# Extra float32r warm-up matmuls on the tensor engine at kernel start, over a zeroed stretch of the hidden-activation buffer

A Trainium2 kernel in raw Bass, reviewed for correctness before it was run.

## The reference

~~~python
import jax, jax.numpy as jnp
from jax import lax
import numpy as np
D_MODEL = 2048
BATCH = 1
SEQ = 256
DEPTH = 1
DEC_BATCH = 8
DEC_SEQ = 4
PAST_LEN = 2048
PAGE_SIZE = 128
RET_HEADS = 4
RET_DK = 256
RET_DV = 512
RET_CHUNK = 128
ROPE_BASE = 10000.0
RET_QK = RET_HEADS * RET_DK
RET_V = RET_HEADS * RET_DV
RWKV_HEADS = 16
RWKV_N = 64
RWKV_W = RWKV_HEADS * RWKV_N
DECAY_LORA = 64
AAA_LORA = 64
GATE_LORA = 160
SHIFT_W = 3 * RWKV_W + DECAY_LORA + AAA_LORA + GATE_LORA
D_FF = 5632
NORM_EPS = 1e-6
GN_EPS_RET = 1e-6
GN_EPS_RWKV = 64e-5
PROJ_W = 2 * RET_QK + 2 * RET_V + SHIFT_W + 2 * D_MODEL
Z_SPLITS = (RET_QK, 2 * RET_QK, 2 * RET_QK + RET_V, 2 * RET_QK + 2 * RET_V,
            2 * RET_QK + 2 * RET_V + SHIFT_W, 2 * RET_QK + 2 * RET_V + SHIFT_W + D_MODEL)
S_SPLITS = (RWKV_W, 2 * RWKV_W, 3 * RWKV_W, 3 * RWKV_W + DECAY_LORA, 3 * RWKV_W + DECAY_LORA + AAA_LORA)
kernel_name = "retention_rwkv7_gated_macaron_step"
def rms_norm(x, g):
    xf = x.astype(jnp.float32)
    y = xf * lax.rsqrt(jnp.mean(xf * xf, axis=-1, keepdims=True) + NORM_EPS)
    return (y * g.astype(jnp.float32)).astype(x.dtype)
def swiglu(x, w_gu, w_down):
    gate, up = jnp.split(x @ w_gu, 2, axis=-1)
    return (jax.nn.silu(gate) * up) @ w_down
def rotary(x, pos):
    half = x.shape[-1] // 2
    inv = 1.0 / (ROPE_BASE ** jnp.linspace(0.0, 1.0, half, dtype=jnp.float32))
    ang = pos[:, None] * inv[None, :]
    cos = jnp.cos(ang)[None, :, None, :]
    sin = jnp.sin(ang)[None, :, None, :]
    x1 = x[..., 0::2]
    x2 = x[..., 1::2]
    return jnp.stack([x1 * cos - x2 * sin, x1 * sin + x2 * cos], axis=-1).reshape(x.shape)
def retention_log_decay():
    return jnp.log(1.0 - 2.0 ** (-5.0 - jnp.arange(RET_HEADS, dtype=jnp.float32)))
def retention_chunk(S, q, k, v, log_g):
    C = q.shape[1]
    idx = jnp.arange(C, dtype=jnp.float32)
    rel = idx[:, None] - idx[None, :]
    mask = jnp.where(rel[None] >= 0, jnp.exp(log_g[:, None, None] * jnp.maximum(rel, 0.0)[None]), 0.0)
    scores = jnp.einsum('bihd,bjhd->bhij', q, k) * mask[None]
    inner = jnp.einsum('bhij,bjhe->bihe', scores, v)
    q_dec = jnp.exp(log_g[None, :] * (idx[:, None] + 1.0))
    cross = jnp.einsum('bihd,bhde->bihe', q, S) * q_dec[None, :, :, None]
    k_dec = jnp.exp(log_g[None, :] * (C - 1.0 - idx[:, None]))
    S_new = (jnp.exp(log_g * C)[None, :, None, None] * S
             + jnp.einsum('bjhd,bjhe->bhde', k * k_dec[None, :, :, None], v))
    return S_new, inner + cross
def retention(q, k, v, S0):
    B, T, H, _ = q.shape
    C = RET_CHUNK if T % RET_CHUNK == 0 else T
    n = T // C
    log_g = retention_log_decay()
    def to_chunks(t):
        return jnp.moveaxis(t.astype(jnp.float32).reshape(B, n, C, H, t.shape[-1]), 1, 0)
    def step(S, inp):
        qc, kc, vc = inp
        return retention_chunk(S, qc, kc, vc, log_g)
    S, o = lax.scan(step, S0.astype(jnp.float32), (to_chunks(q), to_chunks(k), to_chunks(v)))
    return S, jnp.moveaxis(o, 0, 1).reshape(B, T, H, v.shape[-1])
def retention_branch(zq, zk, zv, zg, pos, S0):
    B, T, _ = zq.shape
    q = rotary(zq.reshape(B, T, RET_HEADS, RET_DK).astype(jnp.float32), pos)
    k = rotary(zk.reshape(B, T, RET_HEADS, RET_DK).astype(jnp.float32), pos) * (RET_DK ** -0.5)
    v = zv.reshape(B, T, RET_HEADS, RET_DV)
    S, o = retention(q, k, v, S0)
    o = o * lax.rsqrt(jnp.mean(o * o, axis=-1, keepdims=True) + GN_EPS_RET)
    o = o.reshape(B, T, RET_V) * jax.nn.silu(zg.astype(jnp.float32))
    return S, o.astype(zq.dtype)
def rwkv7_recurrence(S0, r, w, k, v, a, b):
    def step(S, inp):
        rt, wt, kt, vt, at, bt = inp
        sa = jnp.einsum('bhvk,bhk->bhv', S, at)
        S = S * wt[:, :, None, :] + sa[..., None] * bt[:, :, None, :] + vt[..., None] * kt[:, :, None, :]
        return S, jnp.einsum('bhvk,bhk->bhv', S, rt)
    xs = tuple(jnp.moveaxis(t.astype(jnp.float32), 1, 0) for t in (r, w, k, v, a, b))
    S, y = lax.scan(step, S0.astype(jnp.float32), xs)
    return S, jnp.moveaxis(y, 0, 1)
def rwkv7_branch(zs, shift0, S0, p):
    B, T, _ = zs.shape
    f32 = jnp.float32
    zs_prev = jnp.concatenate([shift0[:, None, :].astype(zs.dtype), zs[:, :-1]], axis=1)
    xs = zs + (zs_prev - zs) * p['rwkv_mu']
    xr, xk, xv, xw, xa, xg = jnp.split(xs, S_SPLITS, axis=-1)
    def heads(t):
        return t.reshape(B, T, RWKV_HEADS, RWKV_N)
    w_log = -jax.nn.softplus(-(p['rwkv_w0'] + jnp.tanh(xw) @ p['rwkv_w_up']).astype(f32)) - 0.5
    decay = jnp.exp(-jnp.exp(w_log))
    a_rate = jax.nn.sigmoid((p['rwkv_a0'] + xa @ p['rwkv_a_up']).astype(f32))
    g = (jax.nn.sigmoid(xg) @ p['rwkv_g_up']).astype(f32)
    k = xk.astype(f32)
    kk = heads(k * p['rwkv_k_k'].astype(f32))
    kk = kk * lax.rsqrt(jnp.maximum(jnp.sum(kk * kk, axis=-1, keepdims=True), 1e-24))
    k = heads(k * (1.0 + (a_rate - 1.0) * p['rwkv_k_a'].astype(f32)))
    r = heads(xr.astype(f32))
    v = heads(xv.astype(f32))
    S, y = rwkv7_recurrence(S0, r, heads(decay), k, v, -kk, kk * heads(a_rate))
    mean = jnp.mean(y, axis=-1, keepdims=True)
    var = jnp.mean(jnp.square(y - mean), axis=-1, keepdims=True)
    y = ((y - mean) * lax.rsqrt(var + GN_EPS_RWKV)).reshape(B, T, RWKV_W)
    y = y * p['rwkv_ln_w'].astype(f32) + p['rwkv_ln_b'].astype(f32)
    bonus = jnp.sum(r * k * p['rwkv_r_k'].astype(f32), axis=-1, keepdims=True) * v
    y = (y + bonus.reshape(B, T, RWKV_W)) * g
    return S, y.astype(zs.dtype), zs[:, -1]
def decoder_layer(x, pos, ret_S0, rwkv_S0, shift0, p):
    x = x + 0.5 * swiglu(rms_norm(x, p['norm_ffn1']), p['ffn1_w_gu'], p['ffn1_w_down'])
    h = rms_norm(x, p['norm_mix'])
    z = h @ p['w_in']
    zq, zk, zv, zg, zs, zgr, zgw = jnp.split(z, Z_SPLITS, axis=-1)
    ret_S, o_ret = retention_branch(zq, zk, zv, zg, pos, ret_S0)
    rwkv_S, o_rwkv, shift = rwkv7_branch(zs, shift0, rwkv_S0, p)
    merged = (jax.nn.sigmoid(zgr) * (o_ret @ p['w_ret_o'])
              + jax.nn.sigmoid(zgw) * (o_rwkv @ p['w_rwkv_o']))
    x = x + merged @ p['w_out']
    x = x + 0.5 * swiglu(rms_norm(x, p['norm_ffn2']), p['ffn2_w_gu'], p['ffn2_w_down'])
    return x, ret_S, rwkv_S, shift
def run_trunk(x, pos, ret0, rwkv0, shift0, layer_params, norm_final):
    ret_out, rwkv_out, shift_out = [], [], []
    for l in range(DEPTH):
        p = {name: arr[l] for name, arr in layer_params.items()}
        x, rS, wS, sh = decoder_layer(x, pos, ret0[l], rwkv0[l], shift0[l], p)
        ret_out.append(rS)
        rwkv_out.append(wS)
        shift_out.append(sh)
    return rms_norm(x, norm_final), jnp.stack(ret_out), jnp.stack(rwkv_out), jnp.stack(shift_out)
def setup_inputs(seed: int = 0) -> dict:
    key = jax.random.key(seed)
    ks = jax.random.split(key, 32)
    f32 = jnp.float32
    L = DEPTH
    D = D_MODEL
    def nrm(k, shape, s):
        return jax.random.normal(k, shape, f32) * s
    return {
        "x_prompt": nrm(ks[0], (BATCH, SEQ, D), 1.0),
        "x_sample": nrm(ks[1], (DEC_BATCH, DEC_SEQ, D), 1.0),
        "state_ret": nrm(ks[2], (L, DEC_BATCH, RET_HEADS, RET_DK, RET_DV), 0.3),
        "state_rwkv": nrm(ks[3], (L, DEC_BATCH, RWKV_HEADS, RWKV_N, RWKV_N), 0.3),
        "state_shift": nrm(ks[4], (L, DEC_BATCH, SHIFT_W), 1.0),
        "norm_ffn1": 1.0 + nrm(ks[5], (L, D), 0.05),
        "ffn1_w_gu": nrm(ks[6], (L, D, 2 * D_FF), D ** -0.5),
        "ffn1_w_down": nrm(ks[7], (L, D_FF, D), D_FF ** -0.5),
        "norm_mix": 1.0 + nrm(ks[8], (L, D), 0.05),
        "w_in": nrm(ks[9], (L, D, PROJ_W), D ** -0.5),
        "w_ret_o": nrm(ks[10], (L, RET_V, D), RET_V ** -0.5),
        "rwkv_mu": jax.random.uniform(ks[11], (L, SHIFT_W), f32),
        "rwkv_w0": jax.random.uniform(ks[12], (L, RWKV_W), f32, -4.0, 0.0),
        "rwkv_w_up": nrm(ks[13], (L, DECAY_LORA, RWKV_W), 0.5 * DECAY_LORA ** -0.5),
        "rwkv_a0": nrm(ks[14], (L, RWKV_W), 0.5),
        "rwkv_a_up": nrm(ks[15], (L, AAA_LORA, RWKV_W), AAA_LORA ** -0.5),
        "rwkv_g_up": nrm(ks[16], (L, GATE_LORA, RWKV_W), GATE_LORA ** -0.5),
        "rwkv_k_k": 0.85 + nrm(ks[17], (L, RWKV_W), 0.05),
        "rwkv_k_a": 1.0 + nrm(ks[18], (L, RWKV_W), 0.05),
        "rwkv_r_k": nrm(ks[19], (L, RWKV_HEADS, RWKV_N), 0.1),
        "rwkv_ln_w": 1.0 + nrm(ks[20], (L, RWKV_W), 0.05),
        "rwkv_ln_b": nrm(ks[21], (L, RWKV_W), 0.01),
        "w_rwkv_o": nrm(ks[22], (L, RWKV_W, D), RWKV_W ** -0.5),
        "w_out": nrm(ks[23], (L, D, D), D ** -0.5),
        "norm_ffn2": 1.0 + nrm(ks[24], (L, D), 0.05),
        "ffn2_w_gu": nrm(ks[25], (L, D, 2 * D_FF), D ** -0.5),
        "ffn2_w_down": nrm(ks[26], (L, D_FF, D), D_FF ** -0.5),
        "norm_final": 1.0 + nrm(ks[27], (D,), 0.05),
    }
def reference(x_prompt, x_sample, state_ret, state_rwkv, state_shift,
              norm_ffn1, ffn1_w_gu, ffn1_w_down, norm_mix, w_in, w_ret_o,
              rwkv_mu, rwkv_w0, rwkv_w_up, rwkv_a0, rwkv_a_up, rwkv_g_up,
              rwkv_k_k, rwkv_k_a, rwkv_r_k, rwkv_ln_w, rwkv_ln_b, w_rwkv_o, w_out,
              norm_ffn2, ffn2_w_gu, ffn2_w_down, norm_final):
    layer_params = {
        'norm_ffn1': norm_ffn1, 'ffn1_w_gu': ffn1_w_gu, 'ffn1_w_down': ffn1_w_down,
        'norm_mix': norm_mix, 'w_in': w_in, 'w_ret_o': w_ret_o,
        'rwkv_mu': rwkv_mu, 'rwkv_w0': rwkv_w0, 'rwkv_w_up': rwkv_w_up,
        'rwkv_a0': rwkv_a0, 'rwkv_a_up': rwkv_a_up, 'rwkv_g_up': rwkv_g_up,
        'rwkv_k_k': rwkv_k_k, 'rwkv_k_a': rwkv_k_a, 'rwkv_r_k': rwkv_r_k,
        'rwkv_ln_w': rwkv_ln_w, 'rwkv_ln_b': rwkv_ln_b, 'w_rwkv_o': w_rwkv_o,
        'w_out': w_out, 'norm_ffn2': norm_ffn2, 'ffn2_w_gu': ffn2_w_gu, 'ffn2_w_down': ffn2_w_down,
    }
    Bp, Tp, _ = x_prompt.shape
    Bs, Ts, _ = x_sample.shape
    pos_p = jnp.arange(Tp, dtype=jnp.float32)
    ret0_p = jnp.zeros((DEPTH, Bp, RET_HEADS, RET_DK, RET_DV), jnp.float32)
    rwkv0_p = jnp.zeros((DEPTH, Bp, RWKV_HEADS, RWKV_N, RWKV_N), jnp.float32)
    shift0_p = jnp.zeros((DEPTH, Bp, SHIFT_W), x_prompt.dtype)
    y_prompt, ret_p, rwkv_p, shift_p = run_trunk(x_prompt, pos_p, ret0_p, rwkv0_p, shift0_p,
                                                 layer_params, norm_final)
    pos_s = PAST_LEN + jnp.arange(Ts, dtype=jnp.float32)
    y_sample, ret_s, rwkv_s, shift_s = run_trunk(x_sample, pos_s, state_ret, state_rwkv, state_shift,
                                                 layer_params, norm_final)
    return (y_prompt, y_sample, ret_p, rwkv_p, shift_p, ret_s, rwkv_s, shift_s)
_drawn_inputs = setup_inputs
def setup_inputs(seed=0):
    import zlib
    import numpy as np
    out = dict(_drawn_inputs(seed))
    spreads = {}
    factors = {'rwkv_ln_w': 4.606, 'rwkv_ln_b': 25.687, 'norm_ffn2': 3.068}
    for name, (base, spread) in spreads.items():
        noise = np.random.default_rng([zlib.crc32(name.encode()), seed]).standard_normal(out[name].shape)
        drawn = base * np.exp(spread * noise) if base else spread * noise
        out[name] = __import__('jax').numpy.asarray(drawn.astype(out[name].dtype))
    for name, factor in factors.items():
        out[name] = (out[name] * factor).astype(out[name].dtype)
    return out
~~~

## The kernel before

This version passed the check below.

Parts that the change does not touch are left out, as marked.

~~~python
from contextlib import ExitStack
import numpy as np
import concourse.bass as bass
from concourse import mybir
F32, F32R = mybir.dt.float32, mybir.dt.float32r
ALU, ACT = mybir.AluOpType, mybir.ActivationFunctionType
P = 128
D = 2048
KT = D // P
FF = 5632
HALF = FF // 2
HT = HALF // P
SEQ, SB, ST = 256, 8, 4
NS = SB * ST
T = SEQ + NS
RH, DK, DV = 4, 256, 512
VT = DV // P
RW = 1024
PAIRS = RW // P
N = 64
CH = 64
BLK = 2048
EPS = 1e-6
GN_EPS = 64e-5
KAPPA = float(np.exp(np.float32(-0.5)))
GATE1 = 160 - P
PP = 3 * P + 8
C_W0, C_A0, C_KK, C_KA, C_RK, C_LNW, C_LNB, C_OKA = (3 * P + n for n in range(8))
SHP = 3 * SB + 3
RC = 384 + NS + SB * NS + 11 + NS
C_QD = 384 + NS
C_KD = C_QD + SB * NS
C_KA0, C_KB0, C_KS, C_V1, C_V2, C_K1, C_K2 = (C_KD + n for n in (2, 4, 6, 7, 8, 9, 10))
C_FOLD = C_KD + 11
LEVELS = (2, 4, 8, 16, 32)
NB = 9
SLOTS = 4
LOADS, MIX_LOADS = 2, 10
IDLE = 10
MIX_BLOCKS, MIX_PAIRS = 18, 10
GATE_PAIRS = 2 * D // (2 * P)
GATE_BLOCKS = 2 * GATE_PAIRS
PARTS = 16
LOW_AT = (3, 10)
FIRST_MIX = (2, 5, 8, 11, 14)
RET_PE = ("turned", "scores", "cross0", "kv_s00", "kv_s01", "o_prompt", "kv0", "kv1", "cross1", "kv_s10", "kv_s11", "o_turned",
          "norm")
RET_ACT = ("v_out", "k_out", "v_s_out", "k_s_out", "o_s0", "o_prompt_out", "state0", "state1", "squared", "root")
RET_DVE = ("gathered", "q_owned", "masked", "v_parts", "k_owned", "o_s_added", "o_sample_back", "summed", "done")
EACH_PE = ("lora", "kk_sum", "bonus", "turned", "prods", "prods_s")
EACH_ACT = ("up_high", "square", "gates", "exps", "root", "rk_high", "turned_s", "turned_out")
EACH_DVE = ("up_low", "square_low", "summed", "kk_max", "rk", "rk_low", "abk", "bonus", "masked", "masked_s")
RW_PE = tuple(f"{n}{q}" for q in range(2) for n in EACH_PE) + ("x1", "nv") + tuple(
    f"{w}{s}" for s in LEVELS for w in ("y", "d")) + (
    "gh", "upd0", "u_s", "u1", "upd1", "u2", "upd2", "u_s_turned", "u3", "upd3", "upd_s", "out", "out_s", "mean", "var")
RW_ACT = tuple(f"{n}0" for n in EACH_ACT) + ("eye",) + tuple(f"{n}1" for n in EACH_ACT) + ("nv_out",) + tuple(f"y_out{s}" for s in LEVELS) + (
    "h_out", "us_out", "y_out", "y_high", "y_square", "y_root")
RW_DVE = tuple(f"{n}{q}" for q in range(2) for n in EACH_DVE) + ("x1", "xt1") + tuple(
    f"{x}{s}" for s in LEVELS[:-1] for x in ("xm", "x")) + (f"x{LEVELS[-1]}",) + (
    "u0", "s1", "u1", "s2", "u2", "s3", "u_s", "u3", "s4", "s_add", "s_s", "y", "y_low", "centred", "y_square_low", "done")
RW_POOL = ("lm1", "lm2", "lm4", "v_own") + tuple(f"lm{s}" for s in LEVELS[2:]) + ("u_own",)
RET_GAPS = (("turned", 2.0), ("scores", 3.2), ("kv_s0", 0.8), ("kv_s1", 2.2), ("kv_s2", 2.2), ("kv1", 6.9),
            ("kv_s3", 0.8), ("kv_s4", 2.1), ("kv_s5", 1.3), ("o_turned", 1.7), ("summed", 1.4), ("norm", 0.6))
EACH_GAPS = (("lora", 2.8), ("kk_sum", 3.6), ("kk_root", 4.2), ("kk_exps", 1.6), ("kk_bonus", 1.5), ("turned", 1.7))
RW_GAPS = (("prods_s0", 2.1), ("prods_s1", 4), ("x1", 2.2), ("y2", 0.9), ("d2", 0.9), ("y4", 0.9), ("d4", 0.9), ("y8", 0.9),
           ("d8", 0.9), ("y16", 0.9), ("d16", 0.9), ("y32", 0.9), ("d32", 0.6), ("gh", 1.2), ("upd0", 0.5), ("u1", 0.6), ("upd1", 0.8),
           ("u2", 0.6), ("upd2", 0.8), ("u3", 0.6), ("upd3", 0.6), ("upd_s", 1.2), ("out", 1.8), ("mean", 2.9), ("var", 1))
def each(q):
    return tuple((f"rw_{n}{q}", w) for n, w in EACH_GAPS) + (("rw_" + RW_GAPS[q][0], RW_GAPS[q][1]),)
GAPS = tuple(("ret_" + n, w) for n, w in RET_GAPS) + each(0) + each(1) + tuple(("rw_" + n, w) for n, w in RW_GAPS[2:])
def parts(blocks):
    total, seen, out = sum(w for _, w in GAPS), 0, {}
    for name, w in GAPS:
        first = round(PARTS * blocks * seen / total)
        seen += w
        out[name] = range(first, round(PARTS * blocks * seen / total))
    return out
def last_block(j):
    return 2 * j + 1 if j < 8 else 8 + j
def build(nc, d):
    with ExitStack() as ctx:
        place = [-(-nc.sbuf_base // 32) * 32]
        def sb(name, shape, dt=F32, at=None):
            size = int(np.prod(shape[1:])) * 4
            offset = place[0] if at is None else at
            if at is None:
                place[0] += -(-size // 32) * 32
            return nc.alloc_sbuf_tensor_at("sb_" + name, list(shape), dt, offset=offset)
        def sem(name):
            return ctx.enter_context(nc.semaphore(name))
        psum = ctx.enter_context(nc.psum_tensor("psum", [P, 8, 512], F32))
        raw = sb("raw", [P, 2, BLK])
        w_hi = sb("w_hi", [P, 2, BLK], F32R)
        w_lo = sb("w_lo", [P, 2, BLK], F32R)
        h_hi = sb("h_hi", [P, KT, T], F32R)
        h_lo = sb("h_lo", [P, KT, T], F32R)
        mean_w = sb("mean_w", [P, P])
        head_w = sb("head_w", [P, P], F32R)
        ident = sb("ident", [P, P])
        gains = sb("gains", [P, 4, KT])
        eps_c = sb("eps_c", [P, 2])
        first_root = sb("first_root", [P, 1])
        arena = place[0]
        x = sb("x", [P, KT, T])
        g_hi = sb("g_hi", [P, HT, T], F32R)
        g_lo = sb("g_lo", [P, HT, T], F32R)
        gate = sb("gate", [P, 2, T])
        prod = sb("prod", [P, 2, T])
        sq = sb("sq", [P, 2, T])
        sum_sq = sb("sum_sq", [P, 2, T])
        scale = sb("scale", [P, T])
        xg_at = place[0]
        xg_hi = sb("xg_hi", [P, KT, T], F32R)
        xg_lo = sb("xg_lo", [P, KT, T], F32R)
        first_sq = sb("first_sq", [P, KT, T], at=xg_at)
        ffn_end = place[0]
        place[0] = arena
        o_ret = sb("o_ret", [P, RH * VT, T])
        o_rw = sb("o_rw", [P, PAIRS, T])
        mix = place[0]
        zs_at = place[0]
        zs = sb("zs", [P, 3, 2, 1 + SEQ + SB * (ST + 1)])
        qk_at = place[0]
        qk = sb("qk", [P, 4, T])
        vg = sb("vg", [P, 2, VT, T])
# ... lines 126 to 332 left out
        DOWN = HT * P // 2
# ... lines 334 to 380 left out
            sp.dma_start(raw[:, 0, 0:BLK // 2], first[:, 0:BLK // 2]).then_inc(half_landed, 16)
            sp.dma_start(raw[:, 0, BLK // 2:], first[:, BLK // 2:]).then_inc(raw_landed[0], 16)
            load_x(1)
            load(0, 1, d["gu1"][0, 0, 1])
            load_x(2)
            load_x(3)
            feed(0, d["gu1"], d["down1"])
            run(lora_ph, 1, d["w_lora"], [BLK, BLK])
            run(mix_ph, RH, d["w_mix"], [BLK] * MIX_BLOCKS)
            def store_gate(j):
                sp.wait_ge(gate_z_made, j + 1)
                sp.dma_start(d["gates"][j // PAIRS, j % PAIRS // 2, j % 2], gate_z[:, j % 2, :, :]).then_inc(gate_z_sent[j % 2], 16)
            for n in range(GATE_BLOCKS):
                load(0, gates_ph[0] + n, d["w_gates"][n])
                if n >= 5 and n % 2:
                    store_gate((n - 5) // 2)
            for j in range(2):
                load(0, ret_o_ph[0] + j, d["w_ro"][0, j])
                store_gate(GATE_PAIRS - 2 + j)
            for j in range(2, 4):
                load(0, ret_o_ph[0] + j, d["w_ro"][0, j])
            mixing_over(sp)
            def load_gate(i, j, n):
                wait(sp, gate_used, i * 2 + (n * PAIRS + j - 1))
                sp.dma_start(gate_m[:, j, :, :], d["gates"][n, i, j]).then_inc(gate_back[j], 16)
            def ret_o(i):
                for j in range(4):
                    if not is_first(i):
                        load(i * 4, ret_o_ph[0] + j, d["w_ro"][i, j])
                    if j % 2 == 0:
                        load_gate(i, j // 2, 0)
            loop(sp, PAIRS // 2, ret_o)
            def rw_o(i):
                for j in range(2):
                    load(i * 2, rw_o_ph[0] + j, d["w_wo"][i, j])
                    load_gate(i, j, 1)
            loop(sp, PAIRS // 2, rw_o)
            run(w_out_ph, 4, d["w_out"], [BLK] * 4)
            feed(1, d["gu2"], d["down2"])
            for k in range(KT // 2):
                sp.wait_ge(normed, KT + k + 1)
                sp.dma_start(d["y"][:, 2 * k:2 * k + 2, :], x[:, 2 * k:2 * k + 2, :]).then_inc(stored, 16)
            sp.wait_ge(stored, 16 * (KT // 2))
        @block.tensor
        def _(pe):
            def products(out, wh, wl, xh, xl, start, stop):
                pe.matmul(out, wh, xh, start=start, stop=False)
                pe.matmul(out, wh, xl, start=False, stop=False)
                return pe.matmul(out, wl, xh, start=False, stop=stop)
            def pair(i, ph, j, g, nblk, nk, hi, lo, widths=(P, P), ready=None, halves=False, between=None, unit=8):
                b0, g0, bs, gs = ph
                pe.wait_ge(psum_free[(g0 + g) % 2], i * (gs // 2) + (g0 + g) // 2)
                per = nk * len(widths) // nblk
                u = 0
                for jj in range(j, j + nblk):
                    pe.wait_ge(lo_made, i * (2 * bs) + (2 * (b0 + jj) + (1 if halves else 2)))
                    slot = (b0 + jj) % 2
                    col = 0
                    for n in range(per):
                        if halves and n == per // 2:
                            pe.wait_ge(lo_made, 2 * (jj + 1))
                        if between is not None and u == unit:
                            between()
                        k, m = divmod(u, len(widths))
                        w = widths[m]
                        if ready is not None and m == 0:
                            pe.wait_ge(*ready(k))
                        mm = products(psum[0:w, 2 * ((g0 + g) % 2) + m, 0:T],
                                      w_hi[:, slot, col:col + w], w_lo[:, slot, col:col + w],
                                      hi[:, k, :], lo[:, k, :], k == 0, k == nk - 1)
                        col += w
                        u += 1
                    mm.then_inc(used, 1)
            def norm(r):
                pe.wait_ge(squares, max(2 * r, 1))
                for k in range(2):
                    mm = pe.matmul(psum[:, 4, 0:T], mean_w[:, :], sum_sq[:, k, :], start=(k == 0), stop=(r == 0 and k == 1))
                if r:
                    pe.wait_ge(squares, 2 * r + 1)
                    for k in range(2):
                        mm = pe.matmul(psum[:, 4, 0:T], mean_w[:, :], sq[:, k, :], start=False, stop=(k == 1))
                mm.then_inc(mean_made, 1)
            pe.wait_ge(idle_made, 1)
            for _ in range(IDLE):
                pe.matmul(psum[:, 7, 0:T], prod[:, 0, 0:P], prod[:, 1, :], start=True, stop=True)
            def gained_by(r):
                return lambda k: (gained_lo, r * KT + k + 1)
            def mean(r):
                def run():
                    if r == 0:
                        pe.wait_ge(loaded, 16 * LOADS)
                    norm(r)
                return run
            def feed(n):
                for f in range(2):
                    up_ph, down_ph = (*ffn[n][f][0], 4, 2), (*ffn[n][f][1], 8, 2)
                    def up(i):
                        enter = is_first(i) and f == 0
                        pair(i, up_ph, 0, 0, 2, KT, h_hi, h_lo, ready=gained_by(2 * n) if enter else None, halves=enter and n == 0)
                        pair(i, up_ph, 2, 1, 2, KT, h_hi, h_lo, between=mean(2 * n) if enter else None, unit=8 if n else 16)
                    loop(pe, HT // 2, up)
                    done = (2 * n + f) * (HT // 2)
                    def down(i):
                        pair(i, down_ph, 0, 0, 4, HT, g_hi, g_lo,
                             ready=(lambda k: (hidden_lo, done + k // 2 + 1)) if is_first(i) else None)
                        pair(i, down_ph, 4, 1, 4, HT, g_hi, g_lo)
                    loop(pe, 4, down)
            feed(0)
            pair(0, (*lora_ph, 2, 2), 0, 0, 2, KT, xg_hi, xg_lo, ready=gained_by(1), between=mean(1))
            def last_lora():
                bank = 2 * ((lora_ph[1] + 1) % 2)
                pe.wait_ge(psum_free[(lora_ph[1] + 1) % 2], (lora_ph[1] + 1) // 2)
                pe.wait_ge(lora_gained, 1)
                for n in range(KT // 4):
                    for j in range(4):
                        k = 4 * n + j
                        mm = pe.matmul(psum[j * GATE1:(j + 1) * GATE1, bank, 0:T], lora_w[:, k, :], x[:, k, :], start=(n == 0),
                                       stop=(n == KT // 4 - 1), skip_group_check=True)
                mm.then_inc(strips_made, 1)
            last_lora()
            def projections(i):
                for n in range(MIX_BLOCKS):
                    for q in range(PARTS):
                        if n == 2 and q == 0:
                            pe.wait_ge(mix_loaded, 16 * MIX_LOADS)
                            pe.wait_ge(strips_out, 1)
                            pe.matmul(psum[0:3 * GATE1, 5, 0:T], fold3[:, :], rot[:, 0, :], start=True, stop=True).then_inc(strips_joined, 1)
                        if n == 6 and q == 0:
                            pe.wait_ge(normed_lo, KT)
                        hi, lo = (xg_hi, xg_lo) if n < 6 else (h_hi, h_lo)
                        piece(i, (*mix_ph, MIX_BLOCKS, MIX_PAIRS), n, q, hi, lo)
            def piece(i, ph, n, q, hi=h_hi, lo=h_lo):
                b0, g0, bs, gs = ph
                single = bs == MIX_BLOCKS and n >= 16
                g = g0 + (n - 8 if single else n // 2)
                if q == 0:
                    if single or n % 2 == 0:
                        pe.wait_ge(psum_free[g % 2], i * (gs // 2) + g // 2)
                if q % (PARTS // 2) == 0:
                    pe.wait_ge(lo_made, i * (2 * bs) + (2 * (b0 + n) + 1 + 2 * q // PARTS))
                slot = (b0 + n) % 2
                for u in range(16 // PARTS * q, 16 // PARTS * (q + 1)):
                    k, m = (u, 0) if single else divmod(16 * (n % 2) + u, 2)
                    mm = products(psum[:, 2 * (g % 2) + m, 0:T], w_hi[:, slot, u * P:(u + 1) * P],
                                  w_lo[:, slot, u * P:(u + 1) * P], hi[:, k, :], lo[:, k, :], k == 0, k == KT - 1)
                if q == PARTS - 1:
                    mm.then_inc(used, 1)
            def transpose(out, in_, n=P):
                return pe.transpose(out, in_, ident[0:n, 0:n])
            def retention(h, weave):
                def step(mm):
                    mm.then_inc(ret_pe, 1)
                def after(s, steps, name):
                    pe.wait_ge(s, at(steps, name, h))
                mixed_in(pe, h, 7)
                for tt in range(2):
                    for m in range(VT):
                        transpose(psum[:, 6 + tt, m * P:(m + 1) * P], vg[:, 0, m, tt * P:(tt + 1) * P])
                wait(pe, rw_act, h * len(RW_ACT))
                for tt in range(2):
                    for e in range(2):
                        mm = transpose(psum[:, 4, (2 * tt + e) * P:(2 * tt + e + 1) * P], qk[:, 2 + e, tt * P:(tt + 1) * P])
                step(mm)
                weave("ret_turned")
                after(ret_act, RET_ACT, "v_out")
                for e in range(2):
                    pe.matmul(psum[:, 6, 0:SEQ], qk[:, 2 + e, 0:P], qk[:, e, 0:SEQ], start=(e == 0), stop=(e == 1))
                for e in range(2):
                    pe.matmul(psum[:, 7, 0:P], qk[:, 2 + e, P:SEQ], qk[:, e, P:SEQ], start=(e == 0), stop=(e == 1))
                after(ret_dve, RET_DVE, "gathered")
                for m in range(VT):
# ... lines 552 to 629 left out
            def rwkv(i, weave):
# ... lines 631 to 701 left out
                for t in range(NB):
                    for v in halves:
                        even = ident[v, v].rearrange("p (b two) -> p b two", two=2)[:, :, 0]
                        mm = pe.matmul(psum[v, 5, t * 32:(t + 1) * 32], lm[v, t, :], even, start=True, stop=True)
                    if t:
                        for v, w in across:
                            odd = lm[v, t, :].rearrange("p (b two) -> p b two", two=2)[:, :, 1]
                            mm = pe.matmul(psum[w, 7, t * 32:(t + 1) * 32], ident[v, v], odd, start=True, stop=True)
                step(mm)
# ... lines 711 to 721 left out
                for s in LEVELS:
# ... lines 723 to 738 left out
                    for t in range(0 if s == 2 else 1, NB):
                        if t and s < 32:
                            for v, w in across:
                                y1 = ym[v, t, :].rearrange("p (b two s) -> p b two s", two=2, s=s)[:, :, 0, :]
                                pe.matmul(psum[w, 6, t * 32:(t + 1) * 32], xt[v, t, :], y1, start=True, stop=True)
                        for v in halves:
                            x2 = xt[v, t, :].rearrange("p (b two s) -> p b two s", two=2, s=s)[:, :, 1, :]
                            mm = pe.matmul(psum[v, 7, t * 32:(t + 1) * 32], ym[v, t, :], x2, start=True, stop=True)
                    step(mm)
# ... lines 748 to 774 left out
                for c in range(4):
# ... lines 776 to 796 left out
                    for q in range(2):
                        for n in (1, 2):
                            for hd in range(2):
                                v = halves[hd]
                                right = um[r, tt, hd, q, :] if n == 1 else tok[r, q, tt, 3, v]
                                mm = pe.matmul(psum[v, 6 + h, q * N:(q + 1) * N], tok[r, q, tt, n, v], right,
                                               start=(n == 1), stop=(n == 2), skip_group_check=True)
                    step(mm)
# ... lines 805 to 822 left out
                pe.sem_inc(parted, 1)
                for n, right in ((1, u_own), (2, v_own)):
                    for q in range(2):
                        for hd in range(2):
                            r = quarter(q, hd)
                            mm = pe.matmul(psum[halves[hd], 4 + q, :], tok_s[r, n, :], right[r, :, :],
                                           start=(n == 1), stop=(n == 2), skip_group_check=True)
                step(mm)
# ... lines 831 to 898 left out
        def _(act):
# ... lines 900 to 944 left out
            def feed(n):
                for f in range(2):
# ... lines 947 to 949 left out
                    def hidden_part(i):
                        act.wait_ge(hidden, i + (done + 1))
                        act.activation(g_hi[:, bass.ds(i * 2, 2), :], prod[:, :, :], ACT.Copy).then_inc(hidden_hi, 1)
                    def up(i):
                        if f or not is_first(i):
# ... lines 955 to 1126 left out
            def rwkv(i, weave, final=False):
# ... lines 1128 to 1174 left out
                weave("rw_x1")
                flat = psum[:, 4:6, :].rearrange("p a b -> p (a b)")
                if final:
                    act.wait_ge(ret_dve, at(RET_DVE, "done", i))
                    retention_high(0)
                for level, s in enumerate(LEVELS):
                    after(rw_pe, RW_PE, f"y{s}")
                    n = 0 if s == 2 else 1
                    step(act.activation(ym[:, n:NB, :].rearrange("p a b -> p (a b)"), flat[:, 512 - CH + n * CH:1024], ACT.Copy))
                    weave(f"rw_y{s}")
                    if final:
# ... lines 1186 to 1202 left out
                    ins = act.activation(dst, psum[:, 6 + h, 0:256].rearrange("p (q a t) -> p q a t", q=2, a=2), ACT.Copy)
                    step(ins) if h else ch.do(ins, wait=False)
                after(rw_dve, RW_DVE, "y")
                step(act.activation(y_hi[:, :, :], ysb[:, :, :], ACT.Copy))
                weave("rw_out")
                after(rw_dve, RW_DVE, "centred")
                ch.do(act.activation(ysq[:, :, :], yc[:, :, :], ACT.Square))
                step(act.activation(ysq_hi[:, :, :], ysq[:, :, :], ACT.Copy))
                weave("rw_mean")
                after(rw_pe, RW_PE, "var")
                step(act.activation(y_rms[:, :, :], psum[:, 4:6, 0:T], ACT.Sqrt, bias=eps_c[:, 1:2]))
                weave("rw_var")
            def units_of(i, weave, final=False):
                retention(i, weave)
                rwkv(i, weave, final)
            for n in range(5, MIX_BLOCKS):
                for q in range(PARTS):
                    piece(0, mix_ph, n, q)
            def with_projections(i):
                def mine(n, q):
                    if (n, q) == (last_block(0), PARTS - 1):
                        act.wait_ge(zs_used, i + 1)
                    piece(i, next_ph, n, q)
                units_of(i, Weave(MIX_BLOCKS, mine))
            for i in range(RH - 1):
                with_projections(i)
            units_of(RH - 1, Weave(GATE_BLOCKS, gates_piece), True)
            split(0, ret_o_ph[0] + 1)
            def ret_o(i):
                for j in range(4):
                    if j >= 2 or not is_first(i):
                        split(i * 4, ret_o_ph[0] + j)
                if is_first(i):
                    mixing_over(act)
                    for k in range(PAIRS):
                        act.activation(ow_hi[:, k, :], o_rw[:, k, :], ACT.Copy).then_inc(o_hi, 1)
            loop(act, PAIRS // 2, ret_o)
            def hi_part(i, j):
                act.wait_ge(merged, i * 2 + (j + 1))
                act.activation(m_hi[:, bass.ds(i * 4 + 2 * j, 2), :], prod_m[:, :, :], ACT.Copy).then_inc(merged_hi, 1)
            split(0, rw_o_ph[0])
            split(0, rw_o_ph[0] + 1)
            for n in range(PAIRS):
                split(0, rw_o_ph[0] + n + 2)
                hi_part(n // 2, n % 2)
            for i in range(4):
                for j in range(4):
                    if i or j >= 2:
                        split(i * 4, w_out_ph[0] + j)
                    if j == 1 and i:
                        gain_taken(2, 2 * i - 1)
                    if j == 3:
                        gain_taken(2, 2 * i)
            split(0, ffn[1][0][0][0])
            root_begins()
            split(0, ffn[1][0][0][0] + 1)
            gain_taken(2, KT // 2 - 1)
            feed(1)
            root_begins()
            gain_taken(3, KT // 2 - 1)
            root(3)
        @block.vector
        def _(dve):
            ch = Chain(dve, dve_chain)
            do = ch.do
            def split_half(n, first, half):
                slot, c = first % 2, slice(half * BLK // 2, (half + 1) * BLK // 2)
                dve.wait_ge(hi_made, n * 2 + (2 * first + half + 1))
                dve.tensor_tensor(w_lo[:, slot, c], raw[:, slot, c], w_hi[:, slot, c].bitcast(F32), ALU.subtract).then_inc(lo_made, 1)
            def split(n, first, cols=BLK):
                slot = first % 2
                dve.wait_ge(hi_made, n * 2 + 2 * (first + 1))
                dve.tensor_tensor(w_lo[:, slot, 0:cols], raw[:, slot, 0:cols], w_hi[:, slot, 0:cols].bitcast(F32),
                                  ALU.subtract).then_inc(lo_made, 2)
            def inverse_root(r):
                dve.wait_ge(root_made, r + 1)
                do(dve.reciprocal(scale[:, :], scale[:, :]))
            def gain_low(r, k):
                hi, lo = ((h_hi, h_lo), (xg_hi, xg_lo), (h_hi, h_lo))[r]
                dve.wait_ge(gained, r * KT + k + 1)
                dve.scalar_tensor_tensor(out=lo[:, k, :], in0=x[:, k, :], scalar=gains[:, r, k:k + 1],
                                         in1=hi[:, k, :].bitcast(F32), op0=ALU.mult, op1=ALU.subtract).then_inc(gained_lo, 1)
            do(dve.memset(eps_c[:, 0:1], EPS), wait=False)
            do(dve.memset(eps_c[:, 1:2], GN_EPS))
            dve.sem_inc(eps_made, 1)
            dve.memset(prod[:, :, :], 0.0).then_inc(idle_made, 1)
            def squared(pr):
                do(dve.tensor_tensor(sq[:, :, :], x[:, pr, :], x[:, pr, :], ALU.mult))
            dve.wait_ge(gains_landed, 16)
            for n in range(4):
                dve.wait_ge(x_landed[n], 16)
                for k in range(4 * n, 4 * n + 4):
                    gain_low(0, k)
                if n < 2:
                    split_half(0, n, 0)
                    split_half(0, n, 1)
            def add_first_squares(pairs):
                for k in pairs:
                    dve.wait_ge(first_squares, k + 1)
                    to = first_sq[:, 0:2, :] if k == 1 else sum_sq[:, :, :]
                    do(dve.tensor_tensor(sum_sq[:, :, :], to, first_sq[:, 2 * k:2 * k + 2, :], ALU.add))
            def feed(n):
                for f in range(2):
                    (b, g), (bd, gd) = ffn[n][f]
                    done = (2 * n + f) * (HT // 2)
                    gates = done
                    def product(i):
                        dve.wait_ge(used, i * 4 + (b + 4))
                        wait(dve, hidden_lo, i + done)
                        s = 2 * ((g + 1) % 2)
                        dve.tensor_tensor(prod[:, :, :], psum[:, s:s + 2, 0:T], twice(scale), ALU.mult).then_inc(up_scaled, 1)
                        dve.wait_ge(up_scaled, i + (done + 1))
                        dve.sem_inc(psum_free[(g + 1) % 2], 1)
                        dve.wait_ge(gate_made, i + (gates + 1))
                        dve.tensor_tensor(prod[:, :, :], prod[:, :, :], gate[:, :, :], ALU.mult).then_inc(hidden, 1)
                    def scale_gate(i):
                        dve.wait_ge(used, i * 4 + (b + 2))
                        wait(dve, hidden, i + done)
                        s = 2 * (g % 2)
                        dve.tensor_tensor(gate[:, :, :], psum[:, s:s + 2, 0:T], twice(scale), ALU.mult).then_inc(gate_scaled, 1)
                        dve.wait_ge(gate_scaled, i + (gates + 1))
                        dve.sem_inc(psum_free[g % 2], 1)
                    def low(i):
                        dve.wait_ge(hidden_hi, i + (done + 1))
                        pr = bass.ds(i * 2, 2)
                        dve.tensor_tensor(g_lo[:, pr, :], prod[:, :, :], g_hi[:, pr, :].bitcast(F32),
                                          ALU.subtract).then_inc(hidden_lo, 1)
                    def up(i):
                        if not is_first(i):
                            split(i * 4, b)
                        if not is_first(i):
                            product(i - 1)
                        if f or not is_first(i):
                            split(i * 4, b + 1)
                        if not is_first(i):
                            low(i - 1)
                        split(i * 4, b + 2)
                        if is_first(i) and f == 0:
                            if n == 0:
                                add_first_squares(range(1, 8))
                                dve.sem_inc(squares, 1)
                            split(i * 4, b + 3)
                            inverse_root(2 * n)
                            scale_gate(i)
                        else:
                            scale_gate(i)
                            split(i * 4, b + 3)
                    loop(dve, HT // 2, up)
                    split(0, bd, DOWN)
                    product(HT // 2 - 1)
                    split(0, bd + 1, DOWN)
                    low(HT // 2 - 1)
                    if f == 0:
                        add(4, 8, bd, gd, DOWN, 0.5, following=ffn[n][1][0][0])
                    else:
                        add(4, 8, bd, gd, DOWN, 0.5, 2 * n + 1, None if n else lora_ph[0])
            def twice(v):
                return v[:, :].unsqueeze(1).broadcast_to([P, 2, T])
            def add(times, per, b, g, cols, factor, r=None, following=None):
                def take(i, j):
                    dve.wait_ge(used, i * per + (b + (j + 1) * per // 2))
                    if r == 2:
                        dve.wait_ge(x_back, i * 32 + 16 * (j + 1))
                    s = 2 * ((g + j) % 2)
                    pr = bass.ds(i * 4 + 2 * j, 2)
                    do(dve.scalar_tensor_tensor(out=x[:, pr, :], in0=psum[:, s:s + 2, 0:T], scalar=factor, in1=x[:, pr, :],
                                                op0=ALU.mult, op1=ALU.add))
                    dve.sem_inc(psum_free[(g + j) % 2], 1)
                    if r is None:
                        return
                    if r < 3:
# ... lines 1374 to 1621 left out
            def rwkv(i, weave, final=False):
# ... lines 1623 to 1693 left out
                after(rw_pe, RW_PE, "x1")
                ev = xm[:, :, :].rearrange("p q (b two) -> p q b two", two=2)[:, :, :, 0]
                step(dve.tensor_tensor(ev, ev, psum[:, 5, 0:32 * NB].rearrange("p (q b) -> p q b", q=NB), ALU.add))
                od = xt[:, 1:NB, :].rearrange("p q (b two) -> p q b two", two=2)[:, :, :, 1]
                step(dve.tensor_tensor(od, od, psum[:, 7, 32:32 * NB].rearrange("p (q b) -> p q b", q=NB - 1), ALU.add))
                if not final:
                    shifts_begin(i + 1)
                weave("rw_x1")
                for n, s in enumerate(LEVELS):
# ... lines 1703 to 1708 left out
                    if s < 32:
                        x2 = xm[:, 1:NB, :].rearrange("p q (b two s) -> p q b two s", two=2, s=s)[:, :, :, 0]
                        step(dve.tensor_tensor(x2, x2, psum[:, 6, 32:32 * NB].rearrange("p (q b s) -> p q b s", q=NB - 1, s=s), ALU.add))
                    n = 0 if s == 2 else 1
                    x2 = xt[:, n:NB, :].rearrange("p q (b two s) -> p q b two s", two=2, s=s)[:, :, :, 1]
                    step(dve.tensor_tensor(x2, x2, psum[:, 7, 32 * n:32 * NB].rearrange("p (q b s) -> p q b s", q=NB - n, s=s), ALU.add))
                    after(rw_dve, RW_DVE, f"x{s}")
# ... lines 1716 to 1949 left out
def consts():
# ... lines 1951 to 1963 left out
    pos = np.concatenate([np.arange(SEQ), 2048 + np.tile(np.arange(ST), SB)]).astype(f)
# ... lines 1965 to 1987 left out
    return {k: np.ascontiguousarray(v, dtype=f) for k, v in dict(
# ... lines 1989 to 1992 left out
        run_m=np.tile(run, (P, 1)), trig=np.stack([np.cos(ang), np.sin(ang)], 1), rc=rc).items()}
def kernel(**inputs):
# ... lines 1995 to 2041 left out
    pp[:, 0:3 * GATE1, 2 * P:3 * P] = np.tile(gup[:, P:], (1, 3, 1))
# ... lines 2043 to 2052 left out
    for k in range(3):
# ... lines 2054 to 2056 left out
        lpk[:copies * n, k * SB:(k + 1) * SB] = np.tile(shift[:, c:c + n].T, (copies, 1))
        lpk[:copies * n, 3 * SB + k] = np.tile(mu[c:c + n], copies)
# ... lines 2059 to 2070 left out
    for name, v in arrays.items():
        v = np.ascontiguousarray(v)
        arrs[f"in_{name}"] = v
        d[name] = nc.dram_tensor(f"in_{name}", v.shape, F32, kind="ExternalInput").ap()
    for name, shape in outs.items():
        d[name] = nc.dram_tensor(f"out_{name}", shape, F32, kind="ExternalOutput").ap()
    d["spill"] = nc.dram_tensor("spill", (P, KT, T), F32).ap()
    d["gates"] = nc.dram_tensor("gates", (2, PAIRS // 2, 2, P, 2, T), F32).ap()
# ... lines 2079 to 2093 left out
~~~

## The change

After the ten idle float32 matmuls, the tensor engine runs four more groups of matmuls before the first FFN. They use the float32r path that the real work uses, at several start columns, with the stationary or the moving operand read at a step of two, and once with 256 columns instead of 288. The operands come from the first six rows of `g_hi`, which the vector engine clears beforehand. All results go to the scratch PSUM bank that the idle matmuls already use, so the outputs should not change.

~~~diff
--- before.py
+++ after.py
@@ -36,8 +36,9 @@
 NB = 9
 SLOTS = 4
 LOADS, MIX_LOADS = 2, 10
 IDLE = 10
+WARM, WARM_AT = 16, 16
 MIX_BLOCKS, MIX_PAIRS = 18, 10
 GATE_PAIRS = 2 * D // (2 * P)
 GATE_BLOCKS = 2 * GATE_PAIRS
 PARTS = 16
@@ -462,8 +463,22 @@
                 mm.then_inc(mean_made, 1)
             pe.wait_ge(idle_made, 1)
             for _ in range(IDLE):
                 pe.matmul(psum[:, 7, 0:T], prod[:, 0, 0:P], prod[:, 1, :], start=True, stop=True)
+            flat = g_hi[:, 0:6, :].rearrange("p a b -> p (a b)")[:, WARM_AT:WARM_AT + 1664]
+            apart = flat.rearrange("p (c two) -> p c two", two=2)
+            for right in range(0, 64, 2):
+                for _ in range(WARM):
+                    pe.matmul(psum[:, 7, 0:T], flat[:, 0:P], flat[:, 256 + right:256 + right + T], start=True, stop=True)
+            for right in range(0, 64, 8):
+                for _ in range(WARM):
+                    pe.matmul(psum[:, 7, 0:T], apart[:, 0:P, 0], flat[:, 256 + right:256 + right + T], start=True, stop=True)
+            for right in range(0, 64, 16):
+                for _ in range(WARM):
+                    pe.matmul(psum[:, 7, 0:T], flat[:, 0:P], apart[:, 128 + right // 2:128 + right // 2 + T, 0], start=True, stop=True)
+            for right in range(0, 64, 16):
+                for _ in range(WARM):
+                    pe.matmul(psum[:, 7, 0:256], flat[:, 0:P], flat[:, 256 + right:512 + right], start=True, stop=True)
             def gained_by(r):
                 return lambda k: (gained_lo, r * KT + k + 1)
             def mean(r):
                 def run():
@@ -1284,8 +1299,9 @@
                                          in1=hi[:, k, :].bitcast(F32), op0=ALU.mult, op1=ALU.subtract).then_inc(gained_lo, 1)
             do(dve.memset(eps_c[:, 0:1], EPS), wait=False)
             do(dve.memset(eps_c[:, 1:2], GN_EPS))
             dve.sem_inc(eps_made, 1)
+            do(dve.memset(g_hi[:, 0:6, :].bitcast(F32), 0.0))
             dve.memset(prod[:, :, :], 0.0).then_inc(idle_made, 1)
             def squared(pr):
                 do(dve.tensor_tensor(sq[:, :, :], x[:, pr, :], x[:, pr, :], ALU.mult))
             dve.wait_ge(gains_landed, 16)
~~~

## The check

The check is the build for the chip, then a run in the instruction-level simulator with its race detector on. The run must end, and the outputs must be finite and agree with the reference within bounds. The ways it can end:

A. it passes
B. a data race: two accesses to the same memory (SBUF, PSUM or DRAM) that nothing orders, a PSUM bank conflict among them
C. a semaphore race: a wait that different increments can meet, or an increment or clear that is not ordered with a wait and can change what the wait sees
D. deadlock or hang: instructions wait on each other for ever, whether the build finds the cycle, the simulator stops, or the run times out
E. NaN or inf turns up in an output or on the way
F. wrong values: finite, but they differ from the reference by more than the check allows
G. a read of memory that was never written or still holds another tile's data, or an access out of bounds
H. the build refuses the kernel: no space, an operand or instruction that the hardware rules do not allow, or a check of the builder such as low-precision accumulation
I. the chip stops the program with an error

## The review, before the run

**Initial write of `g_hi` against the new reads.** DVE issues `do(dve.memset(g_hi[:, 0:6, :].bitcast(F32), 0.0))` without `wait=False`. The chain therefore waits for it, as the `eps_c` pair does before `dve.sem_inc(eps_made, 1)`. Only then comes `dve.memset(prod[:, :, :], 0.0).then_inc(idle_made, 1)`. PE stands at `pe.wait_ge(idle_made, 1)` before any idle or warm matmul. Both memsets are ordered before the reads, and `idle_made` still gets one increment.

**Bounds and uninitialised reads.** Six rows of T = 288 give 1728 columns, all cleared. `flat` covers columns 16 to 1679.
- First group: the moving operand ends at 256 + 62 + 288 = 606.
- Strided stationary: `apart[:, 0:P, 0]` reaches column 254 of `flat`. Its moving operand ends at 256 + 56 + 288 = 600.
- Strided moving: the pair index ends at 128 + 24 + 288 = 440, of 832 pairs.
- Last group: 256 + 48 up to 512 + 48, exactly 256 columns for a 256-column output.

No unwritten byte is read, and every shape matches its output.

**Later writes of `g_hi`.** ACT first writes it in `hidden_part`, after `act.wait_ge(hidden, i + (done + 1))`. `hidden` comes from DVE's `product`, which waits for `used` at `b + 4`. PE increments `used` on real matmuls that follow the warm ones in program order. The Trainium skill, on TensorE, says matmuls complete in program order, so the warm reads finish first. The reuse of `prod` after the idle matmuls already rests on the same chain.

**Aliases.** `g_hi` lies between `x` and `g_lo`. The startup alias `first_sq` sits at `xg_at`, beyond it. Mix-phase tensors share the arena, but the first FFN already needs `g_hi` intact until then. An alias in the omitted lines that is live only at startup is unlikely.

**PSUM.** All 768 matmuls (512 + 128 + 64 + 64) write bank 7 with `start=True, stop=True`. One output is at most 288 fp32 columns, within a bank. The FFN pairs use banks 0 to 3 and `norm` uses bank 4. The visible later use of bank 7 starts fresh groups on PE. No engine reads the bank in the warm window, and no accumulation group stays open.

**Semaphores and progress.** The warm matmuls increment nothing. The extra `do` adds one chain step in straight-line code before any loop, exactly like the `eps_c` steps. Other engines merely wait longer for PE, because DMA, ACT and DVE stop at slot limits until `used` moves. No cycle arises.

**Names.** `flat` and `apart` are new in the PE function. The visible nested functions that use `right` bind it themselves. The ACT function's `flat` is a separate local.

**Numerics.** Zeros times zeros produce no NaN, and nothing consumes the result.

**Operand rules: the least trusted place.** The memset writes float32 through a bitcast, while matmuls then consume the buffer as float32r. Every visible producer of a float32r operand, such as the ACT copies and the DVE subtracts, writes with the float32r dtype. If the build demands a float32r writer for each float32r operand, it would refuse this. Zero is exact in any rounding, so only a formal check could object.

The step-two float32r operands are also new. The visible step-two moving operands, `even` and `odd`, appear in products with the float32 `ident`. A rule that float32r needs a unit step would refuse `apart`. All starts are even columns, counts are even, and the output is contiguous. The SBUF page asks for element alignment and partitions from dim 0, and both hold. The PSUM page calls non-contiguous patterns slow, not illegal. No line shown closes the two builder questions completely, but nothing shown forbids either form.

Chances: A 63%, B 3%, C 1%, D 2%, E 1%, F 1%, G 2%, H 26%, I 1%.

Forecast: A.

## The result

The version passed the check. It also gave the right result on a Trainium2 chip.

## Which parts matter

Each of these was run through the same check:

- the change without its part at lines 466 to 466 (from `def gained_by(r):`) of the kernel before: passed the check
- the change without its part at lines 1288 to 1288 (from `dve.memset(prod[:, :, :], 0.0).then_inc(idle_made, 1)`) of the kernel before: read memory that it had not written, or went out of bounds ("RuntimeError: Attempt to read data for sbuf tensor sb_g_hi_61 (id: 18) accessed memory that's uninitialized")

## Why

**Initial contents of `g_hi`.** This is the part the runs decide. With the memset left out, the check stopped with "Attempt to read data for sbuf tensor sb_g_hi_61 (id: 18) accessed memory that's uninitialized". So `do(dve.memset(g_hi[:, 0:6, :].bitcast(F32), 0.0))` is what makes the warm reads legal. With the tensor-engine part left out instead, the check passed, so the clear by itself disturbs nothing that the check sees.

**Order of clear and read.** The clear stands before `dve.memset(prod[:, :, :], 0.0).then_inc(idle_made, 1)`, and it goes through `do` without `wait=False`. PE passes `pe.wait_ge(idle_made, 1)` before its first idle matmul. In the lines shown, `idle_made` still has one increment and one wait, so that wait has one meaning. Placing the clear after that increment would leave the warm reads unordered with it (not run).

**Extent.** Six rows of 288 make 1728 cleared columns. The farthest read is in the third group: pair 128 + 24 + 287 = 439 is column 878 of `flat`, or column 894 of `g_hi` after `WARM_AT`. The contiguous groups stop earlier, at column 605 of `flat`. Clearing only three rows, 864 columns, would have left columns 864 to 894 partly read and unwritten (not run).

**Reuse of `g_hi`.** The real writer is ACT in `hidden_part`, behind `act.wait_ge(hidden, i + (done + 1))`. DVE raises `hidden` in `product`, after `dve.wait_ge(used, i * 4 + (b + 4))`. PE raises `used` from FFN matmuls issued after the warm ones. The Trainium skill's TensorE page says matmuls complete in program order, so every warm read has ended by then. A `hidden` that could rise without a PE completion would break this.

**PSUM.** There are 512 + 128 + 64 + 64 = 768 warm matmuls, each with `start=True, stop=True`, all into bank 7 and at most 288 fp32 columns wide. The FFN pairs use banks 0 to 3 and `norm` uses bank 4. Nothing visible reads bank 7 until much later work. Aiming at banks 0 to 3 would have put the warm writes into banks that other engines drain, though PE order would still put them first (not run).

**Builder rules.** Two forms are new among the lines shown: a float32r operand last written as float32 zeros through a bitcast, and float32r operands read at a step of two. The build took both. All start columns are even, since `WARM_AT` is 16 and the offsets move in even steps.

**Not settled.** No run separates the four matmul groups. None tries an odd start column, a strided output, or the clear with `wait=False`. The `Chain` class and the rest of the memory layout stand in lines left out, so the argument about them rests on the passing check. Whether the warm-up saves any time is not shown.

## On a chip

The version also gave the right result on a Trainium2 chip, so correctness was confirmed there as far as the reported run goes. The cost stays open: no time is shown for the step-two operands or for the warm-up as a whole. The skill's PSUM page says non-contiguous PSUM patterns slow matmuls, but the warm outputs are contiguous in PSUM and the step-two operands lie in SBUF.

## The review in hindsight

The review forecast A and was right. The deciding step was the first one: the clear of `g_hi` goes through the waiting chain, then `idle_made` rises, then PE reads. The run without the memset confirmed that the clear is needed; no run changes its order against the reads. The bounds and the count of 768 matmuls are also correct.

It gave 26% to a refusal by the build and named its two reasons: the float32 bitcast writer and the step-two float32r reads. The lines shown closed neither question, so that reserve was fair. The passing build answers both for exactly these forms.

Two points could have been tighter. The review set the PSUM page's remark on non-contiguous patterns beside the step-two operands, but that remark is about PSUM accesses and these operands lie in SBUF. The review also gave each group's end in its own units and stopped there. Carrying the third group through to `g_hi` columns gives 894 of 1728, which shows how much of the clear is margin. Neither point touches the forecast.

## What to carry to other kernels

When warm-up work reads a buffer that the kernel fills only later, look for an explicit initial write, its extent in the reader's own units, and the semaphore that puts it before the first read. Here, dropping that write turned a pass into an uninitialised read, even though nothing consumes the results. Then trace the buffer's first real writer back to a completion on the reading engine; matmuls complete in program order, so an increment attached to a later matmul itself covers earlier ones.
